# A change to a kernel

A Trainium2 kernel in raw Bass. Each change is traced through the code before it is run; then its result is given, and at the end why.

## The inputs

From the reference program:

~~~python
D_MODEL = 2048
BATCH = 1
SEQ = 256
DEPTH = 2
N_MIXERS = 2
N_GLA_LAYERS = (DEPTH + 1) // 2
N_FOX_LAYERS = DEPTH // 2
GLA_HEADS = 4
GLA_KEY_DIM = D_MODEL // 2
GLA_VAL_DIM = D_MODEL
GLA_HEAD_K = GLA_KEY_DIM // GLA_HEADS
GLA_HEAD_V = GLA_VAL_DIM // GLA_HEADS
GLA_GATE_RANK = 16
GLA_GATE_TEMP = 16.0
GLA_CHUNK = 64
GLA_IN = 2 * GLA_KEY_DIM + 2 * GLA_VAL_DIM + GLA_GATE_RANK
FOX_HEAD_DIM = 128
FOX_HEADS = D_MODEL // FOX_HEAD_DIM
FOX_BLOCK = 128
FOX_IN = 4 * D_MODEL + FOX_HEADS
D_FF = ((8 * D_MODEL + 2) // 3 + 255) // 256 * 256
RMS_EPS = 1e-6
kernel_name = "hybrid_gla_fox_interleaved"
_drawn_inputs = setup_inputs
def setup_inputs(seed: int = 0) -> dict:
    key = jax.random.key(seed)
    ks = jax.random.split(key, 17)
    f32 = jnp.float32
    def nrm(k, shape, scale):
        return jax.random.normal(k, shape, f32) * scale
    D = D_MODEL
    return {
        "x": nrm(ks[0], (BATCH, SEQ, D), 1.0),
        "norm_mix": 1.0 + nrm(ks[1], (DEPTH, D), 0.02),
        "norm_ffn": 1.0 + nrm(ks[2], (DEPTH, D), 0.02),
        "gla_w_in": nrm(ks[3], (N_GLA_LAYERS, D, GLA_IN), D ** -0.5),
        "gla_w_g2": nrm(ks[4], (N_GLA_LAYERS, GLA_GATE_RANK, GLA_KEY_DIM), GLA_GATE_RANK ** -0.5),
        "gla_b_g2": nrm(ks[5], (N_GLA_LAYERS, GLA_KEY_DIM), 0.02),
        "gla_o_gain": 1.0 + nrm(ks[6], (N_GLA_LAYERS, GLA_HEAD_V), 0.02),
        "gla_w_o": nrm(ks[7], (N_GLA_LAYERS, GLA_VAL_DIM, D), GLA_VAL_DIM ** -0.5),
        "fox_w_in": nrm(ks[8], (N_FOX_LAYERS, D, FOX_IN), D ** -0.5),
        "fox_b_f": 1.0 + nrm(ks[9], (N_FOX_LAYERS, FOX_HEADS), 0.1),
        "fox_q_gain": 1.0 + nrm(ks[10], (N_FOX_LAYERS, FOX_HEAD_DIM), 0.02),
        "fox_k_gain": 1.0 + nrm(ks[11], (N_FOX_LAYERS, FOX_HEAD_DIM), 0.02),
        "fox_w_o": nrm(ks[12], (N_FOX_LAYERS, D, D), D ** -0.5),
        "ffn_w_gate": nrm(ks[13], (DEPTH, D, D_FF), D ** -0.5),
        "ffn_w_up": nrm(ks[14], (DEPTH, D, D_FF), D ** -0.5),
        "ffn_w_down": nrm(ks[15], (DEPTH, D_FF, D), D_FF ** -0.5),
    }
def setup_inputs(seed=0):
    import zlib
    import numpy as np
    out = dict(_drawn_inputs(seed))
    spreads = {}
    factors = {'norm_ffn': 3.019,
     'gla_b_g2': 8.0,
     'gla_o_gain': 4.389,
     'fox_b_f': 36.2,
     'fox_q_gain': 32.992,
     'fox_k_gain': 34.592}
    for name, (base, spread) in spreads.items():
        noise = np.random.default_rng([zlib.crc32(name.encode()), seed]).standard_normal(out[name].shape)
        drawn = base * np.exp(spread * noise) if base else spread * noise
        out[name] = __import__('jax').numpy.asarray(drawn.astype(out[name].dtype))
    for name, factor in factors.items():
        out[name] = (out[name] * factor).astype(out[name].dtype)
    return out
~~~

## The kernel

This version passes the check below. Parts that the changes do not touch are left out, as marked.

~~~python
from contextlib import ExitStack
import numpy as np
import concourse.bass as bass
from concourse import mybir
F32 = mybir.dt.float32
F32R = mybir.dt.float32r
U32 = mybir.dt.uint32
ALU = mybir.AluOpType
ACT = mybir.ActivationFunctionType
AX = mybir.AxisListType
P = 128
Q = 32
SLOTS = 4
KC_CHUNK = 2
N = 512
# ... lines 16 to 19 left out
class Lin:
    def __init__(self, base, per=0, reg=None):
        self.base, self.per, self.reg = base, per, reg
    def __add__(self, k):
        return Lin(self.base + k, self.per, self.reg)
    def __mul__(self, k):
        return Lin(self.base * k, self.per * k, self.reg)
    def rounds(self):
        assert self.per % SLOTS == 0
        return Lin(self.base // SLOTS, self.per // SLOTS, self.reg)
    @property
    def v(self):
        return self.base if self.reg is None else self.reg * self.per + self.base
def wait(eng, sem, count):
    if count.reg is not None or count.base > 0:
        eng.wait_ge(sem, count.v)
def build(nc, x, norm_mix, norm_ffn, gla_w_in, gla_w_g2, gla_b_g2, gla_o_gain, gla_w_o,
          fox_w_in, fox_b_f, fox_q_gain, fox_k_gain, fox_w_o, w_gate, w_up, w_down, out):
    S, D = x.shape[1], x.shape[2]
# ... lines 39 to 42 left out
    FT = DFF // N
    HC = DFF // P
    HCH = HC // KC_CHUNK
# ... lines 46 to 49 left out
    GH = D // HV
# ... lines 51 to 55 left out
    C = {}
# ... lines 57 to 69 left out
    SEVEN = 4
    ORDER = [("one", 0, j) for j in range(SEVEN, SEVEN + 6)]
# ... lines 72 to 79 left out
    GU0, GU1 = 3, FT - 1
    PAIRS = 2
    GU = PAIRS * (GU1 - GU0)
    ORDER_GU = [("one", 0, j) for j in range(2, 6)] + [("seven", 0, 0), ("seven", 1, 0), ("one", 0, 6), ("one", 0, 7),
# ... lines 84 to 87 left out
    def gate_step(layer, i):
        base = layer * (GU + DT // 2 * SEVEN) - PAIRS * GU0
        return Lin(base + PAIRS * i) if isinstance(i, int) else Lin(base, PAIRS, i)
    def gate_count(layer, i, per=1):
        base = layer * (GU1 - GU0) - GU0
        return Lin((base + i) * per) if isinstance(i, int) else Lin(base * per, per, i)
    def gate_tile(layer, i):
        return Lin(layer * FT + i) if isinstance(i, int) else Lin(layer * FT, 1, i)
    def gate_chunk(c_up, i):
        return Lin(c_up + 2 * CH * i) if isinstance(i, int) else Lin(c_up, 2 * CH, i)
# ... lines 98 to 102 left out
    with ctx:
# ... lines 104 to 116 left out
        raw = sb("raw", [P, SLOTS, KC_CHUNK * N])
# ... lines 118 to 149 left out
        K = 1024
# ... lines 151 to 177 left out
        ac = at("gla_ac", [P, GH, P], 86 * K)
# ... lines 179 to 193 left out
        s_raw = [over(f"sum_raw{i}", [P, 2, 4, P], a) for i, a in enumerate(s_at)]
        s_lo = [over(f"sum_lo{i}", [P, 2, 4, P], a, F32R) for i, a in enumerate(s_at)]
# ... lines 196 to 198 left out
        g_hi = at("gate_diff_hi", [P, 4, N], 36 * K, F32R)
        g_lo = at("gate_diff_lo", [P, 4, N], 80 * K, F32R)
        g_raw, g_sum = at("gate_diff_raw", [P, 4, N], 80 * K), at("gate_product_sums", [P, 4, N], 80 * K)
        xs_hi, xs_lo = (at(f"x_sum_{i}", [P, PAIRS, 4, P], (32 + 44 * (i == "lo")) * K, F32R) for i in ("hi", "lo"))
        xs_raw = at("x_sum_raw", [P, PAIRS, 4, P], 76 * K)
        d_hi = over("diff_hi", [P, 4, N], xt_at + xt_half, F32R)
        d_lo = over("diff_lo", [P, 4, N], xt_at + 3 * xt_half, F32R)
        d_raw = over("diff_raw", [P, 4, N], xt_at + 3 * xt_half)
        u_sum = over("product_sums", [P, 4, N], xt_at + 3 * xt_half)
        c_dram = nc.dram_tensor("minus_c", [FH, S], F32, kind="Internal").ap()
        acc = ctx.enter_context(nc.psum_tensor("acc", [P, 2, TB, N], F32))
        tp = ctx.enter_context(nc.psum_tensor("tp", [P, 4, S], F32))
        wk = ctx.enter_context(nc.psum_tensor("wk", [P, 2, N], F32))
        wk4 = wk[:, :, :].rearrange("p b (f t) -> p (b f) t", t=S)
        landed = [sem(f"chunk_landed_{s}") for s in range(SLOTS)]
        hi_done, lo_done, chunk_used = sem("hi_done"), sem("lo_done"), sem("chunk_used")
# ... lines 215 to 251 left out
        diff_raw, diff_hi, diff_lo, diff_used = (sem("differences_made"), sem("differences_high"),
                                                 sem("differences_low"), sem("seven_products"))
        x_sum_raw, x_sum_hi, x_sum_lo = sem("x_sums_made"), sem("x_sums_high"), sem("x_sums_low")
        diff_part = sem("first_differences_made")
        moved = sem("squares_moved")
        p1_gate, gate_sums, gate_joined, up_joined = (sem("first_gate_product_read"), sem("gate_sums_made"),
                                                      sem("gate_joined"), sem("up_joined"))
        p1_read, u_made, x_joined = sem("first_product_read"), sem("product_sums_made"), sem("x_joined")
        seven_acc = [tp[:, 2 * i:2 * i + 2, :].rearrange("p a t -> p (a t)") for i in range(2)]             + [wk[:, i, :] for i in range(2)]
        block = ctx.enter_context(nc.Block())
        GAIN_MIX0, GAIN_MIX1, GAIN_FFN0, GAIN_FFN1, GAIN_O, BIAS_G, GAIN_QK = 0, 16, 32, 48, 64, 68, 76
        ROW_LOADS = 5
        @block.sync
        def _(sp):
            def load(src, row, col, c, j):
                slot = j % SLOTS
                wait(sp, lo_done, c + (j - SLOTS + 1))
                sp.dma_start(
                    raw[:, slot, :].rearrange("p (k n) -> p k n", n=N),
                    src[row:row + KC_CHUNK * P, bass.ds(col, N) if not isinstance(col, int) else slice(col, col + N)]
                    .rearrange("(k p) n -> p k n", p=P)).then_inc(landed[slot], 16)
            def project(src, col0, tiles, c0):
                with sp.Fori(0, tiles // 2) as i:
                    for j in range(2 * CH):
                        load(src, j % CH * KC_CHUNK * P, i * (2 * N) + (col0 + j // CH * N),
                             Lin(c0, 2 * CH, i), j)
            def swiglu(layer, c_up, c_down):
                g_up = G[f"ffn{layer}"]
                def move(t):
                    n = g_up + t
                    sp.wait_ge(turned, n + 1)
                    sp.wait_ge(tp_hi, n)
                    sp.wait_ge(tp_lo, n)
                    if t == 0:
                        sp.wait_ge(x_sum_raw, layer + 1)
                    elif t <= SEVEN // 2:
                        sp.wait_ge(sum_raw, layer * (SEVEN // 2) + t)
                    for i in range(4):
                        for j in range(4):
                            sp.dma_start(hraw[Q * j:Q * j + Q, i, :], ht_sq[Q * i:Q * i + Q, j, :]) \
                                .then_inc(moved, 16)
                plain = [("one", j // CH, j % CH) for j in range(2 * CH)]
                for i in range(FT):
                    for n, (kind, t, j) in enumerate(ORDER_GU if GU0 <= i < GU1 else plain):
                        load((w_gate, w_up)[t][layer], j * KC_CHUNK * P, i * N, gate_chunk(c_up, i), n)
                        if i and n == CH - 1:
                            move(i - 1)
                for i in range(DT // 2):
                    for n, (kind, t, j) in enumerate(ORDER):
                        load(w_down[layer], j * KC_CHUNK * P, i * (2 * N) + t * N, Lin(c_down + 2 * HCH * i), n)
                        if i == 0 and n == CH - 1:
                            move(FT - 1)
            def load_x(h):
                s = slice(h * KC_CHUNK * P, (h + 1) * KC_CHUNK * P)
                sp.dma_start(xres[:, :, s], x[0, :, s].rearrange("(b p) n -> p b n", p=P)) \
                    .then_inc(x_landed[h], 16)
            x_before = {0: (0,), 1: (1,), 2: (2,), 3: (3,), 4: (4, 5), 5: (6,), 6: (7,)}
            for j in range(2 * CH):
                for h in x_before.get(j, ()):
                    load_x(h)
                load(gla_w_in[0], j % CH * KC_CHUNK * P, j // CH * N, Lin(C["gla_in"]), j)
# ... lines 313 to 319 left out
            for b in range(TB):
                sp.wait_ge(staged, G["ffn1"] + FT + DT + b)
                sp.dma_start(out[0, b * P:(b + 1) * P, (DT - 1) * N:DT * N], stage[:, b, :]).then_inc(last_stored, 16)
            sp.wait_ge(last_stored, 16 * TB)
        @block.tensor
        def _(pe):
# ... lines 326 to 334 left out
            def tile(pair, c, off, hi, lo, chunks=CH, turn_n=None, mid=None, before=None, ready=None,
                     rows_first=False, second=ident):
                for j in range(chunks):
# ... lines 338 to 350 left out
                    slot = (c.base + off + j) % SLOTS
                    wait(pe, lo_done, c + (off + j + 1))
                    order = [(r, b) for r in range(KC_CHUNK) for b in range(TB)]
                    if rows_first and j == chunks - 1:
                        order = [(r, b) for b in range(TB) for r in range(KC_CHUNK)]
                    for r, b in order:
                        k = j * KC_CHUNK + r
                        wh = w_hi[:, slot, r * N:(r + 1) * N]
                        wl = w_lo[:, slot, r * N:(r + 1) * N]
                        o = acc[:, pair, b, :]
                        xh, xl = hi[:, k, b * P:(b + 1) * P], lo[:, k, b * P:(b + 1) * P]
                        pe.matmul(o, xh, wh, start=(k == 0), stop=False)
                        pe.matmul(o, xh, wl, start=False, stop=False)
                        last = pe.matmul(o, xl, wh, start=False, stop=(k == chunks * KC_CHUNK - 1))
                        if rows_first and j == chunks - 1 and (r, b) == (KC_CHUNK - 1, 0):
# ... lines 366 to 371 left out
            def seven_products(c, n, j, step, first, last, ends, layer):
                a, b = (c + n) % SLOTS, (c + n + 1) % SLOTS
                i, jj = j // 2, j % 2
                k = KC_CHUNK * j
                block0, block1 = slice(0, P), slice(P, S)
                upper, lower = slice(0, N), slice(N, 2 * N)
                pe.wait_ge(lo_done, c + n + 2)
                if first:
                    pe.wait_ge(sum_lo, SEVEN // 2 * (layer + 1))
                three(seven_acc[0], ht_hi[:, k, block0], ht_lo[:, k, block0], w_hi[:, a, upper], w_lo[:, a, upper],
                      first, last)
                three(acc[:, 0, 0, :], ht_hi[:, k + 1, block0], ht_lo[:, k + 1, block0], w_hi[:, a, lower],
# ... lines 384 to 394 stand in the diff
                      d_lo[:, 3, :], False, ends).then_inc(diff_used, 1)
            def gate_up(layer, c_up, i):
                c = gate_chunk(c_up, i)
                step = gate_step(layer, i)
                block0, block1 = slice(0, P), slice(P, S)
                upper, lower = slice(0, N), slice(N, 2 * N)
                for n, (kind, t, j) in enumerate(ORDER_GU):
                    a = (c.base + n) % SLOTS
                    if kind == "seven" and t == 0:
                        b, first, last = a + 1, j == 0, j == PAIRS - 1
                        k = KC_CHUNK * j
                        wait(pe, lo_done, c + (n + 2))
                        if isinstance(i, int) and first:
                            pe.wait_ge(x_sum_lo, layer + 1)
                        three(seven_acc[0], xt_hi[:, k, block0], xt_lo[:, k, block0], w_hi[:, a, upper],
                              w_lo[:, a, upper], first, last)
                        three(acc[:, 0, 0, :], xt_hi[:, k + 1, block0], xt_lo[:, k + 1, block0], w_hi[:, a, lower],
# ... lines 412 to 420 stand in the diff
                    elif kind == "one":
                        wait(pe, lo_done, c + (n + 1))
                        for r in range(KC_CHUNK):
                            for b in range(TB):
                                k = KC_CHUNK * j + r
                                rows, cols = slice(b * P, (b + 1) * P), slice(r * N, (r + 1) * N)
                                begins = r == 0 and (n == 0 or (t == 1 and b == 1 and j == PAIRS))
                                last = three(acc[:, t, b, :], xt_hi[:, k, rows], xt_lo[:, k, rows], w_hi[:, a, cols],
                                             w_lo[:, a, cols], begins, n == 2 * CH - 1 and r == KC_CHUNK - 1)
                        last.then_inc(chunk_used, 1)
            def down(c, layer, ready):
                for pp in range(DT // 2):
                    c0 = c + pp * 2 * HCH
                    for n, (kind, t, j) in enumerate(ORDER):
                        if kind == "seven":
                            if t == 0:
                                seven_products(c0, n, j, down_step(layer, pp, j), j == 0,
                                               j == SEVEN - 1, n + 1 == LAST0, layer)
                            continue
                        if pp == 0 and t == 0 and j == HCH - 2:
                            pe.wait_ge(tp_hi, ready)
                            pe.wait_ge(tp_lo, ready)
                        slot = (c0 + n) % SLOTS
                        pe.wait_ge(lo_done, c0 + n + 1)
                        ends = (t == 1 and j == HCH - 1) or n == LAST0
                        final = n == 2 * HCH - 1 and layer == 1 and pp == DT // 2 - 1
                        order = [(r, b) for r in range(KC_CHUNK) for b in range(TB)]
                        if final:
                            order = [(r, b) for b in range(TB) for r in range(KC_CHUNK)]
                        for r, b in order:
                            k = KC_CHUNK * j + r
                            rows, cols = slice(b * P, (b + 1) * P), slice(r * N, (r + 1) * N)
                            begins = r == 0 and (n == 0 or (t == 1 and b == 1 and j == SEVEN))
                            last = three(acc[:, t, b, :], ht_hi[:, k, rows], ht_lo[:, k, rows], w_hi[:, slot, cols],
                                         w_lo[:, slot, cols], begins, ends and r == KC_CHUNK - 1)
                            if final and (r, b) == (KC_CHUNK - 1, 0):
# ... lines 457 to 473 left out
            def out_and_ffn(c_o, g_o, c_up, g_up, c_down, g_down, second):
# ... lines 475 to 477 left out
                tile(0, Lin(c_up), 0, xt_hi, xt_lo, turn_n=Lin(g_up - 1))
                tile(1, Lin(c_up), CH, xt_hi, xt_lo)
                with pe.Fori(1, GU0) as i:
                    cc = Lin(c_up, 2 * CH, i)
# ... lines 482 to 484 left out
                gate_up(layer, c_up, GU0)
                with pe.Fori(GU0 + 1, GU1) as i:
                    gate_up(layer, c_up, i)
                for i in range(GU1, FT):
                    tile(0, Lin(c_up + 2 * CH * i), 0, xt_hi, xt_lo)
                    tile(1, Lin(c_up + 2 * CH * i), CH, xt_hi, xt_lo)
                pe.wait_ge(tp_hi, g_up + FT - 1)
                pe.wait_ge(tp_lo, g_up + FT - 1)
                down(c_down, int(g_down is None), g_up + FT)
            def half_turn(h):
# ... lines 495 to 500 left out
                for kk in range(KC_CHUNK):
                    for b in range(TB):
                        k = KC_CHUNK * h + kk
# ... lines 504 to 541 left out
            def level_product(m):
                kind = levels[m]
# ... lines 544 to 653 left out
        def _(ac):
            chain = [0]
            def link(ins):
                ins.then_inc(act_chain, 1)
                chain[0] += 1
                ac.wait_ge(act_chain, chain[0])
            def hi(c, j):
                slot = (c.base + j) % SLOTS
                cj = c + j
                wait(ac, landed[slot], cj.rounds() * 16 + 16)
                wait(ac, chunk_used, cj + (1 - SLOTS))
                nc.scalar.activation(w_hi[:, slot, :], raw[:, slot, :], ACT.Copy).then_inc(hi_done, 1)
# ... lines 666 to 683 left out
            def long_tail(c, off):
                with ac.Fori(0, 3) as i:
                    for j in range(SLOTS):
                        hi(Lin(c.base + off + 8, SLOTS, i), j)
                for j in range(20, HCH):
                    hi(c, off + j)
            def sums_hi(i):
                ac.wait_ge(sum_raw, i + 1)
                nc.scalar.activation(s_hi[i % (SEVEN // 2)][:, :, :, :], s_raw[i % (SEVEN // 2)][:, :, :, :],
                                     ACT.Copy).then_inc(sum_hi, 1)
            def read_p1(g):
# ... lines 695 to 702 stand in the diff
                    for n, (kind, t, j) in enumerate(ORDER):
                        if (kind, t) == ("seven", 1):
                            slot = (c0 + n) % SLOTS
                            ac.wait_ge(landed[slot], (c0 + n) // SLOTS * 16 + 16)
                            ac.wait_ge(chunk_used, c0 + n + 1 - SLOTS)
                            nc.scalar.activation(w_hi[:, slot, N:2 * N], raw[:, slot, N:2 * N],
                                                 ACT.Copy).then_inc(hi_done, 1)
                            diff_high(down_step(layer, pp, j))
                        else:
                            hi(Lin(c0), n)
                        if (pp, n) in events:
                            events[pp, n]()
            def gate_up(layer, c_up, i, silu, turn):
                c = gate_chunk(c_up, i)
                for n, (kind, t, j) in enumerate(ORDER_GU):
                    if (kind, t) == ("seven", 1):
                        slot = (c.base + n) % SLOTS
                        wait(ac, landed[slot], (c + n).rounds() * 16 + 16)
# ... lines 721 to 728 stand in the diff
                        silu()
                    if n == 14:
                        wait(ac, diff_used, gate_step(layer, i) + PAIRS)
                        nc.scalar.activation(g_sum[:, 0, :], seven_acc[0], ACT.Copy).then_inc(p1_gate, 1)
                        turn()
            def x_sums_hi(layer):
                ac.wait_ge(x_sum_raw, layer + 1)
                nc.scalar.activation(xs_hi[:, :, :, :], xs_raw[:, :, :, :], ACT.Copy).then_inc(x_sum_hi, 1)
            def squares(n, norm, t):
                src = stage[:, :, :] if n is not None else xres[:, :, t * N:(t + 1) * N]
                if n is not None:
                    ac.wait_ge(staged, n + 1)
                elif t:
                    ac.wait_ge(squared, t)
                for b in range(TB):
                    last = nc.scalar.activation(act[:, b, :], src[:, b, :], ACT.Square,
                                                accum_out=sumsq[:, norm, b, t:t + 1])
                last.then_inc(squared, 1)
            def turn_x(n, gain, t, src=tp):
                ac.wait_ge(turned, n + 1)
                for kk in range(4):
                    k = 4 * t + kk
                    last = nc.scalar.activation(xt_hi[:, k, :], src[:, kk, :], ACT.Copy,
                                                scale=gcol[:, gain + k:gain + k + 1])
                last.then_inc(tp_hi, 1)
            def turn_h(layer, n, t):
                wait(ac, moved, (t + (layer * FT + 1)) * 256)
                dst = ht_hi[:, bass.ds(t.v * 4, 4), :] if t.reg is not None else ht_hi[:, 4 * t.base:4 * t.base + 4, :]
                nc.scalar.activation(dst.rearrange("p k (b i c) -> p (k b) i c", b=TB, c=Q), HQ,
                                     ACT.Copy).then_inc(tp_hi, 1)
            def turn_y(n, t, gain):
                ac.wait_ge(turned, n + 1)
                if gain is None:
                    nc.scalar.activation(yt_hi[:, 4 * t:4 * t + 4, :], tp[:, :, :], ACT.Copy).then_inc(tp_hi, 1)
                    return
                for kk in range(4):
                    last = nc.scalar.activation(yt_hi[:, 4 * t + kk, :], tp[:, kk, :], ACT.Copy,
                                                scale=gcol[:, gain + kk:gain + kk + 1])
                last.then_inc(tp_hi, 1)
            def scaled(dst, pair, used, scale, func, done, free=None):
# ... lines 769 to 771 left out
                for b in range(TB):
                    last = nc.scalar.activation(dst(b), acc[:, pair, b, :], func,
                                                scale=scale[:, b:b + 1])
                last.then_inc(done, 1)
            def narrow_split(src, hl, which):
                ac.wait_ge(narrow_landed[which], 16)
                nc.scalar.activation(hl[:, :], src[:, :], ACT.Copy).then_inc(narrow_hi, 1)
            def narrow_read(which):
                ac.wait_ge(narrow_mm, which + 1)
                nc.scalar.activation(narrow[:, :], wk[0:R, 0, 0:S], ACT.Copy)
                nc.scalar.activation(narrow_low[:, :], wk[Q:Q + R, 0, 0:S], ACT.Copy).then_inc(narrow_out, 1)
            def out_and_ffn(c_o, g_o, c_up, g_up, c_down, g_down, norm, first, first_turn, after):
# ... lines 784 to 789 left out
                def silu(i):
                    count = i if isinstance(i, int) else 0
                    reg = i is not None and not isinstance(i, int)
                    wait(ac, chunk_used, Lin(c_up + CH, 2 * CH, i) if reg else Lin(c_up + (2 * count + 1) * CH))
# ... lines 794 to 801 left out
                tile(Lin(c_up), 0, lambda: squares(g_o + 3, norm, 3), lambda: turn_x(g_o + 3, gain, 3))
                layer = int(g_down is None)
                tile(Lin(c_up), CH, lambda: silu(None), lambda: x_sums_hi(layer))
                for i in range(1, 1 + SEVEN // 2):
                    cc = Lin(c_up + i * 2 * CH)
# ... lines 807 to 809 left out
                assert GU0 == 1 + SEVEN // 2
                def silu_joined(i, k):
                    wait(ac, gate_joined, gate_count(layer, i) + (k + 1))
# ... lines 813 to 816 left out
                gate_up(layer, c_up, GU0, lambda: None, lambda: turn_h(layer, Lin(g_up - 1 + GU0), Lin(GU0 - 1)))
                with ac.Fori(GU0 + 1, GU1) as i:
                    gate_up(layer, c_up, i, lambda: silu_joined(i, -1), lambda: turn_h(layer, Lin(g_up - 1, 1, i), Lin(-1, 1, i)))
                for i in range(GU1, FT):
                    cc = Lin(c_up + i * 2 * CH)
                    tile(cc, 0, (lambda: silu_joined(GU1, -1)) if i == GU1 else None)
# ... lines 823 to 831 left out
                down(c_down, layer, events)
            def load_narrow(dst, src, which):
                ac.wait_ge(pad_made, 1 + which)
                ac.dma_start(dst[:, 0:KC * NW].rearrange("p (k r) -> p k r", r=NW)[:, :, 0:R],
                             src.rearrange("(k p) r -> p k r", p=P)).then_inc(narrow_landed[which], 16)
# ... lines 837 to 871 left out
            c0 = Lin(C["gla_in"])
            def gla_rstd():
# ... lines 874 to 876 left out
                nc.scalar.activation(grstd[:, 1:2], wk[:, 1, 1:2], ACT.Copy).then_inc(grstd_ready, 1)
# ... lines 878 to 889 left out
            def gate_weights():
                ac.wait_ge(small_landed, 64)
                nc.scalar.activation(w_g2s[:, :], w_g2[:, :], ACT.Copy).then_inc(g2_hi, 1)
            def z_read(half):
                ac.wait_ge(z_mm, half + 1)
# ... lines 895 to 981 left out
            def scale_k(t):
# ... lines 983 to 987 left out
                nc.scalar.activation(s, s, ACT.Copy, scale=gqk[:, 0:1]).then_inc(k_scaled, 1)
# ... lines 989 to 1018 left out
            def prob_read(h0):
                for h in (h0, h0 + 1):
                    ac.wait_ge(prob_turned, h + 1)
                    src = tp[:, 2 * (h % 2):2 * (h % 2) + 2, :].rearrange("p a t -> p (a t)")
                    nc.scalar.activation(pT[:, h, :], src[:, 0:3 * P], ACT.Copy).then_inc(pT_done, 1)
# ... lines 1024 to 1048 left out
        def _(ve):
            chain = [0]
            def link(ins):
                ins.then_inc(dve_chain, 1)
                chain[0] += 1
                ve.wait_ge(dve_chain, chain[0])
            def lo(c, j):
                slot = (c.base + j) % SLOTS
                wait(ve, hi_done, c + (j + 1))
                nc.vector.tensor_tensor(w_lo[:, slot, :], raw[:, slot, :], w_hi[:, slot, :].bitcast(F32),
                                        ALU.subtract).then_inc(lo_done, 1)
            def tile(c, off, empty=None, turned_tile=None, mid=None, chunks=CH, late=None, swaps=None, after_8=None,
                     swapped_tile=None):
                for j in range(8):
                    lo(c, off + j)
# ... lines 1064 to 1075 left out
                if chunks > CH:
                    if after_8 is not None:
                        after_8()
                    with ve.Fori(0, 3) as i:
                        for j in range(SLOTS):
                            lo(Lin(c.base + off + 8, SLOTS, i), j)
                    for j in range(20, HCH):
                        lo(c, off + j)
            def add_x(n, m, pair, used, t, saved):
# ... lines 1085 to 1090 left out
                nc.vector.tensor_tensor(stage[:, :, :], acc[:, pair, :, :], xres[:, :, t * N:(t + 1) * N],
                                        ALU.add).then_inc(staged, 1)
            def turn_x(n, gain, t, src=tp):
                ve.wait_ge(tp_hi, n + 1)
                for kk in range(4):
                    k = 4 * t + kk
                    last = nc.vector.scalar_tensor_tensor(
                        out=xt_lo[:, k, :], in0=src[:, kk, :], scalar=gcol[:, gain + k:gain + k + 1],
                        in1=xt_hi[:, k, :].bitcast(F32), op0=ALU.mult, op1=ALU.subtract)
                last.then_inc(tp_lo, 1)
            QUADS = [(i, j) for i in range(4) for j in range(4)]
            def swap_h(n, first, count):
# ... lines 1103 to 1106 left out
                src = stage[:, :, :].rearrange("p b (k c) -> p b k c", c=P)
                dst = hraw[:, :, :].rearrange("p k (b t) -> p b k t", t=P)
                for i, j in QUADS[first:first + count]:
                    last = nc.vector.transpose(dst[32 * j:32 * j + 32, :, :, 32 * i:32 * i + 32],
                                               src[32 * i:32 * i + 32, :, :, 32 * j:32 * j + 32])
# ... lines 1112 to 1119 left out
            def turn_h(layer, n, t):
                wait(ve, moved, (t + (layer * FT + 1)) * 256)
                wait(ve, tp_hi, n + 1)
                s = bass.ds(t.v * 4, 4) if t.reg is not None else slice(4 * t.base, 4 * t.base + 4)
                hi, low = (h[:, s, :].rearrange("p k (b i c) -> p (k b) i c", b=TB, c=Q) for h in (ht_hi, ht_lo))
                nc.vector.tensor_tensor(low, HQ, hi.bitcast(F32), ALU.subtract).then_inc(tp_lo, 1)
            def sums(i):
                src = hraw[:, :, :].rearrange("p i (j r b c) -> p r b j i c", r=KC_CHUNK, b=TB, c=Q)
                a11, a12, a21, a22 = (src[:, r, b] for b in range(TB) for r in range(KC_CHUNK))
# ... lines 1129 to 1131 left out
                nc.vector.tensor_tensor(dst[:, 2], a11, a21, ALU.subtract)
                link(nc.vector.tensor_tensor(dst[:, 0], a21, a22, ALU.add))
                link(nc.vector.tensor_tensor(dst[:, 1], dst[:, 0], a11, ALU.subtract))
                nc.vector.tensor_tensor(dst[:, 3], a12, dst[:, 1], ALU.subtract).then_inc(sum_raw, 1)
            def sums_lo(i):
# ... lines 1137 to 1139 left out
                nc.vector.tensor_tensor(s_lo[ii][:, :, :, :], s_raw[ii][:, :, :, :], s_hi[ii][:, :, :, :].bitcast(F32),
                                        ALU.subtract).then_inc(sum_lo, 1)
            def x_sums(layer):
                both = slice(0, PAIRS * KC_CHUNK)
                link(nc.vector.tensor_tensor(hraw[:, both, :], xt_hi[:, both, :].bitcast(F32),
                                             xt_lo[:, both, :].bitcast(F32), ALU.add))
                src = hraw[:, both, :].rearrange("p (j r) (b t) -> p j r b t", r=KC_CHUNK, t=P)
                a11, a12, a21, a22 = (src[:, :, r, b, :] for b in range(TB) for r in range(KC_CHUNK))
                nc.vector.tensor_tensor(xs_raw[:, :, 2, :], a11, a21, ALU.subtract)
                link(nc.vector.tensor_tensor(xs_raw[:, :, 0, :], a21, a22, ALU.add))
                link(nc.vector.tensor_tensor(xs_raw[:, :, 1, :], xs_raw[:, :, 0, :], a11, ALU.subtract))
                nc.vector.tensor_tensor(xs_raw[:, :, 3, :], a12, xs_raw[:, :, 1, :],
                                        ALU.subtract).then_inc(x_sum_raw, 1)
            def x_sums_low(layer):
                ve.wait_ge(x_sum_raw, layer + 1)
                ve.wait_ge(x_sum_hi, layer + 1)
                nc.vector.tensor_tensor(xs_lo[:, :, :, :], xs_raw[:, :, :, :], xs_hi[:, :, :, :].bitcast(F32),
                                        ALU.subtract).then_inc(x_sum_lo, 1)
            def gate_up(layer, c_up, i, hidden, turn, swap):
                c = gate_chunk(c_up, i)
                step = gate_step(layer, i)
# ... lines 1161 to 1189 stand in the diff
                        swap()
                    if n == 14:
                        wait(ve, p1_gate, gate_count(layer, i) + 1)
                        nc.vector.tensor_tensor(g_sum[:, 2, :], seven_acc[2], g_sum[:, 0, :],
                                                ALU.add).then_inc(gate_sums, 1)
                    if n == 15:
                        wait(ve, moved, gate_tile(layer, i) * 256)
# ... lines 1197 to 1201 left out
                        nc.vector.tensor_tensor(g_sum[:, 3, :], seven_acc[1], g_sum[:, 1, :],
                                                ALU.add).then_inc(gate_sums, 1)
                        wait(ve, chunk_used, c + 10)
                        nc.vector.tensor_tensor(act[:, :, :], acc[:, 0, :, :], g_sum[:, 0:2, :],
                                                ALU.add).then_inc(gate_joined, 1)
                    if n == 15:
                        turn()
# ... lines 1209 to 1221 stand in the diff
                p1, p5, p6, p7 = seven_acc
                x = [[xres[:, b, (t + i) * N:(t + i + 1) * N] for b in range(TB)] for i in range(2)]
                u = [u_sum[:, i, :] for i in range(4)]
                if part == 0:
                    ve.wait_ge(p1_read, g + 1)
                    nc.vector.tensor_tensor(x[0][0], x[0][0], u[0], ALU.add).then_inc(x_joined, 1)
                    nc.vector.tensor_tensor(u[0], p6, u[0], ALU.add).then_inc(u_made, 1)
                elif part == 1:
# ... lines 1230 to 1232 left out
                elif part == 2:
# ... lines 1234 to 1238 left out
                    nc.vector.tensor_tensor(x[1][0], x[1][0], u[2], ALU.add).then_inc(x_joined, 1)
                    nc.vector.tensor_tensor(x[1][1], x[1][1], u[3], ALU.add).then_inc(x_joined, 1)
                    ve.wait_ge(x_joined, 4 * g + 4)
            def down(c, layer, events):
                for pp in range(DT // 2):
                    c0 = c + pp * 2 * HCH
# ... lines 1245 to 1260 stand in the diff
                            events[pp, n]()
            def turn_y(n, t, gain):
                ve.wait_ge(tp_hi, n + 1)
                if gain is None:
                    nc.vector.tensor_tensor(yt_lo[:, 4 * t:4 * t + 4, :], tp[:, :, :],
                                            yt_hi[:, 4 * t:4 * t + 4, :].bitcast(F32),
                                            ALU.subtract).then_inc(tp_lo, 1)
                    return
                for kk in range(4):
                    k = 4 * t + kk
                    last = nc.vector.scalar_tensor_tensor(
                        out=yt_lo[:, k, :], in0=tp[:, kk, :], scalar=gcol[:, gain + kk:gain + kk + 1],
                        in1=yt_hi[:, k, :].bitcast(F32), op0=ALU.mult, op1=ALU.subtract)
                last.then_inc(tp_lo, 1)
            def narrow_split(src, hl, which):
                ve.wait_ge(narrow_hi, which + 1)
                w, v = (t[:, 0:KC * NW].rearrange("p (k r) -> p k r", r=NW) for t in (src, hl))
                nc.vector.tensor_tensor(v[:, :, Q:Q + R], w[:, :, 0:R], v[:, :, 0:R].bitcast(F32),
                                        ALU.subtract).then_inc(narrow_lo, 1)
# ... lines 1280 to 1284 left out
            def out_and_ffn(c_o, g_o, c_up, g_up, c_down, g_down, m, norm, first, first_turn, saved):
# ... lines 1286 to 1294 left out
                def hidden(i):
                    wait(ve, chunk_used, Lin(c_up + (i.base + 1) * 2 * CH, i.per * 2 * CH, i.reg))
# ... lines 1297 to 1307 left out
                tile(Lin(c_up), 0, lambda: add_o(3), lambda: turn_x(g_o + 3, gain, 3))
                tile(Lin(c_up), CH, mid=lambda: x_sums(norm // 2))
                def squares(n):
                    return lambda j: squares_h(n) if j == 3 else None
                tile(Lin(c_up), 2 * CH, lambda: hidden(Lin(0)), swaps=squares(Lin(g_up)))
# ... lines 1313 to 1316 left out
                tile(Lin(c_up), 3 * CH, None, lambda: turn_sums(Lin(g_up), 0))
                x_sums_low(layer)
                for i in range(2, 1 + SEVEN // 2):
                    sums_lo(layer * (SEVEN // 2) + i - 2)
                    n = Lin(g_up - 1 + i)
                    tile(Lin(c_up + i * 2 * CH), 0, lambda: hidden(Lin(i - 1)), swaps=squares(n))
                    tile(Lin(c_up + i * 2 * CH), CH, None, lambda: turn_sums(n, i - 1))
                sums_lo(layer * (SEVEN // 2) + SEVEN // 2 - 1)
                def hidden_joined(i):
                    end = gate_chunk(c_up, i)
                    wait(ve, chunk_used, end)
                    wait(ve, gate_sums, gate_count(layer, i, 3))
# ... lines 1329 to 1332 left out
                    wait(ve, up_joined, gate_count(layer, i))
# ... lines 1334 to 1338 left out
                gate_up(layer, c_up, GU0, lambda: hidden(Lin(GU0 - 1)), lambda: turn_h(layer, Lin(g_up - 1 + GU0), Lin(GU0 - 1)),
                        lambda: squares_h(Lin(g_up - 1 + GU0)))
                with ve.Fori(GU0 + 1, GU1) as i:
                    gate_up(layer, c_up, i, lambda: hidden_joined(i), lambda: turn_h(layer, Lin(g_up - 1, 1, i), Lin(-1, 1, i)),
                            lambda: squares_h(Lin(g_up - 1, 1, i)))
                for i in range(GU1, FT):
                    cc = Lin(c_up + 2 * CH * i)
                    n = Lin(g_up - 1 + i)
                    tile(cc, 0, lambda: hidden_joined(i) if i == GU1 else hidden(Lin(i - 1)),
# ... lines 1348 to 1350 left out
                def swapped(n, pp, at):
                    for i, where in enumerate(at):
# ... lines 1353 to 1359 left out
                for t, pp, n in ((0, 0, DONE + 4), (1, 1, 2), (2, 1, DONE + 4)):
                    used = c_down + (t + 1) * HCH if t % 2 else c_down + (t // 2) * 2 * HCH + LAST0 + 1
# ... lines 1362 to 1372 left out
            c0 = Lin(C["gla_in"])
# ... lines 1374 to 1382 left out
            def swap_qk(t, first, count):
# ... lines 1384 to 1386 left out
                src = stage[:, :, :].rearrange("p b (k c) -> p b k c", c=P)
# ... lines 1388 to 1404 left out
            def narrow_T_read():
# ... lines 1406 to 1413 left out
                nc.vector.tensor_tensor(nrS[2 * Q:2 * Q + R, :], nrT[:, :], nrS[0:R, :].bitcast(F32),
                                        ALU.subtract).then_inc(nr_split, 1)
                ve.wait_ge(g2_hi, 1)
                s = slice(Q, Q + R)
                nc.vector.tensor_tensor(w_g2s[s, :], w_g2[s, :], w_g2s[s, :].bitcast(F32), ALU.subtract).then_inc(g2_lo, 1)
            def z_read(half):
                ve.wait_ge(z_mm, half + 1)
                ve.wait_ge(z_abs, half + 1)
# ... lines 1422 to 1426 left out
            def gate_u():
# ... lines 1428 to 1430 left out
                nc.vector.scalar_tensor_tensor(out=bT[:, :, :], in0=uu[:, :, :], scalar=1.0, in1=absz[:, :, :],
                                               op0=ALU.subtract, op1=ALU.subtract).then_inc(u_done, 1)
# ... lines 1433 to 1436 left out
            def running_sums():
# ... lines 1438 to 1448 left out
                nc.vector.tensor_tensor(dec[:, :, P:S], gtot[:, :, 1:2].to_broadcast([P, GF, P]), bT[:, :, P:S],
                                        ALU.subtract).then_inc(b_done, 1)
# ... lines 1451 to 1470 left out
            def keep(m):
# ... lines 1472 to 1475 left out
                if m:
                    src = wk[:, 0, :].rearrange("p (h t) -> p h t", h=GH)
# ... lines 1478 to 1535 left out
            def swap_heads(t, first):
                if first == 0:
                    ve.wait_ge(fqk_staged, t + 1)
                src = stage[:, :, :].rearrange("p b (k c) -> p b k c", c=P)
# ... lines 1540 to 1559 left out
            def minus_c():
                ve.wait_ge(la_done, 2)
                nc.vector.tensor_tensor_scan(fz[:, 1, :], fz[:, 2, :], fz[:, 0, :], 0.0, ALU.add,
                                             ALU.subtract).then_inc(c_ready, 1)
# ... lines 1564 to 1634 left out
            for b in range(TB):
# ... lines 1636 to 1638 left out
                else:
                    ve.wait_ge(chunk_used, C["down1"] + DT * HCH)
# ... lines 1641 to 1643 left out
        def _(po):
            chain = [0]
            def link(ins):
                ins.then_inc(pool_chain, 1)
                chain[0] += 1
                po.wait_ge(pool_chain, chain[0])
# ... lines 1650 to 1693 left out
            nc.gpsimd.tensor_tensor(dec[:, :, 0:P], bT[:, :, P - 1:P].to_broadcast([P, GF, P]), bT[:, :, 0:P],
                                    ALU.subtract).then_inc(d_done, 1)
# ... lines 1696 to 1739 left out
            nc.gpsimd.tensor_tensor(fz[:, 0, :], fz[:, 0, :], fz[:, 4, :], ALU.subtract).then_inc(la_done, 1)
# ... lines 1741 to 1778 left out
~~~

## The check

Each version is built for the chip and then run in the instruction-level simulator with its race detector on. The run must end, and the outputs must be finite and agree with the reference within bounds. A version can fail by a data race, a semaphore race, a deadlock, NaN or inf, wrong values, a read of memory that it has not written, or a refusal by the build. The simulator fills memory that was never written with NaN and refuses most reads of bytes that still belong to an earlier tile. The race detector takes semaphore waits and drains, with what follows from them, as order. Queue order serves between TensorE's matmuls and transposes, except in the row-tile case below; on another engine it does not order a compute instruction's write after an earlier compute instruction's read, whatever the distance. It also counts as data races, when nothing orders them, two engines on one PSUM bank and 32-partition quadrant, reads included; two matmuls from different row tiles of one tiling mode into one bank and quadrant; and two Pool instructions in which different Q7 cores both read or both write the same 16 partitions, the cores being counted from each operand's start partition. A wait on an engine's compute instruction covers its earlier compute instructions. Most reads of SBUF or PSUM bytes last written under another tensor's name are refused, padding included.

## Change 1, to the kernel above

~~~diff
--- before.py
+++ after.py
@@ -384,11 +384,12 @@
                       w_lo[:, a, lower], False, ends).then_inc(chunk_used, 1)
                 three(acc[:, 1, 0, :], s_hi[i][:, jj, 3, :], s_lo[i][:, jj, 3, :], w_hi[:, b, lower],
                       w_lo[:, b, lower], first, False).then_inc(chunk_used, 1)
-                pe.wait_ge(diff_lo, step + 1)
+                pe.wait_ge(diff_lo, 2 * step + 1)
                 three(seven_acc[1], s_hi[i][:, jj, 0, :], s_lo[i][:, jj, 0, :], d_hi[:, 0, :], d_lo[:, 0, :],
                       first, last)
                 three(seven_acc[3], s_hi[i][:, jj, 2, :], s_lo[i][:, jj, 2, :], d_hi[:, 1, :], d_lo[:, 1, :],
                       first, last)
+                pe.wait_ge(diff_lo, 2 * step + 2)
                 three(seven_acc[2], s_hi[i][:, jj, 1, :], s_lo[i][:, jj, 1, :], d_hi[:, 2, :], d_lo[:, 2, :],
                       first, last)
                 three(acc[:, 0, 1, :], ht_hi[:, k + 1, block1], ht_lo[:, k + 1, block1], d_hi[:, 3, :],
@@ -412,9 +413,10 @@
                               w_lo[:, a, lower], False, last).then_inc(chunk_used, 1)
                         three(acc[:, 1, 0, :], xs_hi[:, j, 3, :], xs_lo[:, j, 3, :], w_hi[:, b, lower],
                               w_lo[:, b, lower], first, False).then_inc(chunk_used, 1)
-                        wait(pe, diff_lo, step + (j + 1))
+                        wait(pe, diff_lo, (step + (j + 1)) * 2 + (-1))
                         three(seven_acc[1], xs_hi[:, j, 0, :], xs_lo[:, j, 0, :], g_hi[:, 0, :], g_lo[:, 0, :], first, last)
                         three(seven_acc[3], xs_hi[:, j, 2, :], xs_lo[:, j, 2, :], g_hi[:, 1, :], g_lo[:, 1, :], first, last)
+                        wait(pe, diff_lo, (step + (j + 1)) * 2)
                         three(seven_acc[2], xs_hi[:, j, 1, :], xs_lo[:, j, 1, :], g_hi[:, 2, :], g_lo[:, 2, :], first, last)
                         three(acc[:, 0, 1, :], xt_hi[:, k + 1, block1], xt_lo[:, k + 1, block1], g_hi[:, 3, :],
                               g_lo[:, 3, :], False, last).then_inc(diff_used, 1)
@@ -695,8 +697,10 @@
                 ac.wait_ge(diff_used, down_step(g // (DT // 2), g % (DT // 2), SEVEN - 1) + 1)
                 nc.scalar.activation(u_sum[:, 0, :], seven_acc[0], ACT.Copy).then_inc(p1_read, 1)
             def diff_high(step):
-                ac.wait_ge(diff_raw, step + 1)
-                nc.scalar.activation(d_hi[:, :, :], d_raw[:, :, :], ACT.Copy).then_inc(diff_hi, 1)
+                for half in range(2):
+                    two = slice(2 * half, 2 * half + 2)
+                    ac.wait_ge(diff_raw, 2 * step + 1 + half)
+                    nc.scalar.activation(d_hi[:, two, :], d_raw[:, two, :], ACT.Copy).then_inc(diff_hi, 1)
             def down(c, layer, events):
                 for pp in range(DT // 2):
                     c0 = c + pp * 2 * HCH
@@ -721,8 +725,10 @@
                         wait(ac, chunk_used, c + (n + 1 - SLOTS))
                         nc.scalar.activation(w_hi[:, slot, N:2 * N], raw[:, slot, N:2 * N],
                                              ACT.Copy).then_inc(hi_done, 1)
-                        wait(ac, diff_raw, gate_step(layer, i) + (j + 1))
-                        nc.scalar.activation(g_hi[:, :, :], g_raw[:, :, :], ACT.Copy).then_inc(diff_hi, 1)
+                        for half in range(2):
+                            two = slice(2 * half, 2 * half + 2)
+                            wait(ac, diff_raw, (gate_step(layer, i) + (j + 1)) * 2 + (half - 1))
+                            nc.scalar.activation(g_hi[:, two, :], g_raw[:, two, :], ACT.Copy).then_inc(diff_hi, 1)
                     else:
                         hi(c, n)
                     if n == 1:
@@ -1161,29 +1167,30 @@
                 sums = gate_count(layer, i, 3)
                 for n, (kind, t, j) in enumerate(ORDER_GU):
                     a = (c.base + n) % SLOTS
+                    if kind == "one" or t == 0:
+                        lo(c, n)
                     if (kind, t) == ("seven", 0):
                         b = a + 1
-                        wait(ve, landed[a], (c + n).rounds() * 16 + 16)
                         wait(ve, landed[b], (c + (n + 1)).rounds() * 16 + 16)
                         wait(ve, diff_used, step + j)
                         two = raw[:, b, :].rearrange("p (r n) -> p r n", n=N)
                         nc.vector.tensor_tensor(g_raw[:, 0:2, :], two, raw[:, a:b + 1, 0:N],
-                                                ALU.subtract).then_inc(diff_part, 1)
-                        wait(ve, diff_part, gate_count(layer, i, 2 * PAIRS) + (2 * j + 1))
+                                                ALU.subtract).then_inc(diff_raw, 1)
+                        wait(ve, diff_raw, (step + (j + 1)) * 2 + (-1))
                         nc.vector.tensor_tensor(g_raw[:, 2, :], raw[:, b, N:2 * N], g_raw[:, 0, :],
                                                 ALU.subtract).then_inc(diff_part, 1)
-                        wait(ve, diff_part, gate_count(layer, i, 2 * PAIRS) + (2 * j + 2))
+                        wait(ve, diff_part, step + (j + 1))
                         nc.vector.tensor_tensor(g_raw[:, 3, :], raw[:, a, N:2 * N], g_raw[:, 2, :],
                                                 ALU.subtract).then_inc(diff_raw, 1)
                     if (kind, t) == ("seven", 1):
                         wait(ve, hi_done, c + (n + 1))
                         nc.vector.tensor_tensor(w_lo[:, a, N:2 * N], raw[:, a, N:2 * N],
                                                 w_hi[:, a, N:2 * N].bitcast(F32), ALU.subtract).then_inc(lo_done, 1)
-                        wait(ve, diff_hi, step + (j + 1))
-                        nc.vector.tensor_tensor(g_lo[:, :, :], g_raw[:, :, :], g_hi[:, :, :].bitcast(F32),
-                                                ALU.subtract).then_inc(diff_lo, 1)
-                    else:
-                        lo(c, n)
+                        for half in range(2):
+                            pair = slice(2 * half, 2 * half + 2)
+                            wait(ve, diff_hi, (step + (j + 1)) * 2 + (half - 1))
+                            nc.vector.tensor_tensor(g_lo[:, pair, :], g_raw[:, pair, :], g_hi[:, pair, :].bitcast(F32),
+                                                    ALU.subtract).then_inc(diff_lo, 1)
                     if n == 2:
                         hidden()
                     if n == 3:
@@ -1209,13 +1216,15 @@
             def differences(c, n, step):
                 a, b = (c + n) % SLOTS, (c + n + 1) % SLOTS
                 assert b == a + 1
-                ve.wait_ge(landed[a], (c + n) // SLOTS * 16 + 16)
                 ve.wait_ge(landed[b], (c + n + 1) // SLOTS * 16 + 16)
                 if step:
                     ve.wait_ge(diff_used, step)
                 two = raw[:, b, :].rearrange("p (r n) -> p r n", n=N)
-                link(nc.vector.tensor_tensor(d_raw[:, 0:2, :], two, raw[:, a:b + 1, 0:N], ALU.subtract))
-                link(nc.vector.tensor_tensor(d_raw[:, 2, :], raw[:, b, N:2 * N], d_raw[:, 0, :], ALU.subtract))
+                nc.vector.tensor_tensor(d_raw[:, 0:2, :], two, raw[:, a:b + 1, 0:N], ALU.subtract).then_inc(diff_raw, 1)
+                ve.wait_ge(diff_raw, 2 * step + 1)
+                nc.vector.tensor_tensor(d_raw[:, 2, :], raw[:, b, N:2 * N], d_raw[:, 0, :],
+                                        ALU.subtract).then_inc(diff_part, 1)
+                ve.wait_ge(diff_part, step + 1)
                 nc.vector.tensor_tensor(d_raw[:, 3, :], raw[:, a, N:2 * N], d_raw[:, 2, :],
                                         ALU.subtract).then_inc(diff_raw, 1)
             def join(g, t, part):
@@ -1245,16 +1254,19 @@
                     for n, (kind, t, j) in enumerate(ORDER):
                         step = down_step(layer, pp, j)
                         if (kind, t) == ("seven", 0):
+                            lo(Lin(c0), n)
                             differences(c0, n, step)
-                        if (kind, t) == ("seven", 1):
+                        elif (kind, t) == ("seven", 1):
                             slot = (c0 + n) % SLOTS
                             ve.wait_ge(hi_done, c0 + n + 1)
                             nc.vector.tensor_tensor(w_lo[:, slot, N:2 * N], raw[:, slot, N:2 * N],
                                                     w_hi[:, slot, N:2 * N].bitcast(F32),
                                                     ALU.subtract).then_inc(lo_done, 1)
-                            ve.wait_ge(diff_hi, step + 1)
-                            nc.vector.tensor_tensor(d_lo[:, :, :], d_raw[:, :, :], d_hi[:, :, :].bitcast(F32),
-                                                    ALU.subtract).then_inc(diff_lo, 1)
+                            for half in range(2):
+                                pair = slice(2 * half, 2 * half + 2)
+                                ve.wait_ge(diff_hi, 2 * step + 1 + half)
+                                nc.vector.tensor_tensor(d_lo[:, pair, :], d_raw[:, pair, :], d_hi[:, pair, :].bitcast(F32),
+                                                        ALU.subtract).then_inc(diff_lo, 1)
                         else:
                             lo(Lin(c0), n)
                         if (pp, n) in events:
~~~

### Trace

1. The hunks, in order.
   - PE `seven_products`: one `diff_lo` wait becomes two, at `2 * step + 1` and `2 * step + 2`.
   - PE `gate_up`: the same split, at `(step + (j + 1)) * 2 + (-1)` and `* 2`.
   - ACT `diff_high`: `d_hi` is made in two halves, each waiting on `diff_raw` and incrementing `diff_hi`.
   - ACT `gate_up`: the same for `g_hi`.
   - DVE `gate_up`: `lo(c, n)` moves to the top of the trip, before the differences. The `landed[a]` wait goes, `diff_raw` counts two per step, `diff_part` counts one per step, and `g_lo` is made in halves.
   - DVE `differences`: the `landed[a]` wait goes, the `link` calls become `diff_raw` and `diff_part`, and the last increment of `diff_raw` stays.
   - DVE `down`: `lo(Lin(c0), n)` now precedes `differences`, and `d_lo` is made in halves.

2. PE and ACT counts. Gate layer 0, i = 3: `base = -PAIRS * GU0 = -6`, plus 6, gives step 0. For j = 0, DVE raises `diff_raw` to 1 (rows 0:2) and 2 (row 3). ACT waits `(0+1)*2 + (half-1)`, that is 1 and 2, and raises `diff_hi` to 1 and 2. DVE waits 1 and 2, and raises `diff_lo` to 1 and 2. PE waits 1, then 2. For j = 1 the values are 3 and 4. At i = 4, `gate_step` gives 2, so j = 0 uses 5 and 6. The counts agree. `down_step` stands in left-out lines; its use as a running step is consistent with `ve.wait_ge(diff_used, step)` and the old `step + 1` waits.

3. Do the products match the halves? The first two use `d_hi[:, 0, :]` and `[:, 1, :]`, the half covered by the first wait. The next two use rows 2 and 3, after the second wait. The gate version has the same rows. This closes at the two PE waits.

4. `diff_part`: one increment per step, made by the row 2 instruction. Gate waits `step + (j + 1)`, so 1, 2, then 3 at i = 4; down waits `step + 1`. Row 2 reads row 0 only after `diff_raw` reaches `2*step + 1`, and row 3 reads row 2 only after `diff_part`. Each increment in the chain comes from DVE and is waited for before the next one, so no other increment can meet these waits.

5. In-place halves. `g_raw` and `g_lo` both lie at `80 * K`. DVE writes `g_lo[:, 0:2, :]` while ACT may still read `g_raw[:, 2:4, :]`. With N = 512 fp32, a row is 2048 bytes, so the halves occupy bytes 0 to 4095 and 4096 to 8191 and do not meet. ACT's read of the first half precedes DVE's overwrite through `diff_hi`. `d_raw` and `d_lo` share `xt_at + 3 * xt_half` in the same way. Overwriting `g_hi` after PE's earlier use is ordered by `wait(ve, diff_used, step + j)` before `diff_raw`.

6. The removed `landed[a]` wait. Does anything still order the difference's read of `raw[:, a, ...]` after the DMA landed? `lo(c, n)` waits `hi_done` at `c + n + 1`. ACT's `hi` waits `landed[slot]` at `cj.rounds() * 16 + 16` before that increment. The chain DMA, ACT, DVE closes this side; `landed[b]` is still waited for directly.

7. The other side: what keeps the next DMA out of slot a until the differences have read it? The loader prints `wait(sp, lo_done, c + (j - SLOTS + 1))` and then `dma_start` into `raw[:, slot, :]`, with no other wait inside `load`. For chunk n + 4, which reuses slot a, the wait is `lo_done >= c + n + 1`. That value is exactly the increment by `lo(c, n)`. Before the change, `lo(c, n)` stood after all the difference instructions of trip n, so its completion covered them. Now it stands first.

8. Gate by hand: `ORDER_GU` has `("seven", 0, 0)` at n = 4. Take i = 3, with c aligned so that a = 0 and b = 1. DVE runs `lo(c, 4)`, and `lo_done` becomes c + 5. It then waits for `landed[1]` and `diff_used`, and only afterwards reads `raw[:, 0:2, 0:N]`, and last `raw[:, 0, N:2N]` for row 3. SP's load of chunk 8 into slot 0 waits for `lo_done >= c + 5` and is released by that first increment. Could `move(i - 1)`, issued after chunk 7, supply an order? It waits on `turned`, `tp_hi`, `tp_lo` and `sum_raw`. The printed `swap()` follows the n = 3 trip, and the `tp` counts asked for belong to the preceding turn. None of these follows the n = 4 differences.

9. Down by hand: `ORDER` begins with six `("one", 0, j)` for j = 4 to 9. The first seven pair therefore would stand at n = 6 and 7, as far as the printed prefix shows. `lo(Lin(c0), 6)` raises `lo_done` to c0 + 7; `differences` then runs three dependent instructions reading `raw` slot a, with semaphore round trips between them. The load of n = 10 into that slot waits for `c0 + 10 - 4 + 1 = c0 + 7`, already met. For pp = 1 there is no `move` in the way at all. Slot b is safe: chunk n + 5 waits for `lo_done >= c + n + 2`, made by the `("seven", 1)` trip after the differences.

10. Could `landed`, `chunk_used` or queue order close it? The loader names none of them. ACT waits for `chunk_used` before `w_hi`, but that guards `w_hi`, not `raw`. The Trainium skill's DMA page says a semaphore wait occurs on the issuing sequencer before dispatch. Here that is SP's `lo_done` wait, which carries only DVE work up to `lo(c, n)`.

11. Deadlock check: `lo(c, n)` needs ACT's `hi` for n, which precedes ACT's difference copies at n + 1. ACT then needs `diff_raw`, which DVE supplies in trip n. No cycle appears.

12. Weighing: the counts, the halves and the landing order hold. The reuse of `raw` slot a does not: a DMA write to it is unordered with DVE's later difference reads, on every seven pair. If the DMA lands early the values would also be wrong, but the missing order itself should be reported first by the race detector.

Verdict before the run: it fails with a data race (chance of passing: 4 in 100).

### Result

The version failed with a data race.

~~~text
RaceCondition: Single-core race (core 0)
WRITE(raw) without proper synchronization with prior op READ(raw) which is DVE instruction #468, but this WRITE is only synchronized with DVE instructions through #467. The current op is SDMA packets on HWDGE queue of SP (qSPDynamicHW) engines 0,1,2,3,4,5,6,7,8,9,10,11,12,13,14,15 (#240 on engine 0).
Prior Instruction I-14741 : DVE TensorTensor wait:S[chunk_landed_1]>=736 out=[dt.float32@gate_diff_raw_94_set:[[2048, 128], [1, 1024]]] in=[dt.float32@raw_set+1024:[[4096, 128], [1, 1024]], dt.float32@raw_set:[[4096, 128], [1024, 2], [1, 512]]] op=AluOpType.subtract  update:S[differences_made]++1
Current Instruction I-591 :  SP DMACopy wait:S[lo_done]>=181 out=[dt.float32@raw_set:[[4096, 128], [512, 2], [1, 512]]] in=[dt.float32@in_ffn_w_gate_dram_set+1443328:[[5632, 128], [720896, 2], [1, 512]]] queue=qSPDynamicHW mode=Copy oob_is_err=True cce_op=AluOpType.bypass single_packet=False ant_dge_precooked=True  update:S[chunk_landed_0]+=16
~~~

## Trying a fix

Steps 7 and 8 found it. `raw` read #468 waits for `chunk_landed_1` at 736, so b is chunk 181 and a is 180. `lo(c, 4)`, #467, already satisfies load 184's `lo_done` at 181. That increment must follow the differences, in `down` too, restoring direct `landed[a]` waits.

~~~diff
--- before.py
+++ after.py
@@ -1168,8 +1168,7 @@
                 for n, (kind, t, j) in enumerate(ORDER_GU):
                     a = (c.base + n) % SLOTS
-                    if kind == "one" or t == 0:
-                        lo(c, n)
                     if (kind, t) == ("seven", 0):
                         b = a + 1
+                        wait(ve, landed[a], (c + n).rounds() * 16 + 16)
                         wait(ve, landed[b], (c + (n + 1)).rounds() * 16 + 16)
                         wait(ve, diff_used, step + j)
@@ -1192,4 +1191,6 @@
                             nc.vector.tensor_tensor(g_lo[:, pair, :], g_raw[:, pair, :], g_hi[:, pair, :].bitcast(F32),
                                                     ALU.subtract).then_inc(diff_lo, 1)
+                    else:
+                        lo(c, n)
                     if n == 2:
                         hidden()
@@ -1217,4 +1218,5 @@
                 a, b = (c + n) % SLOTS, (c + n + 1) % SLOTS
                 assert b == a + 1
+                ve.wait_ge(landed[a], (c + n) // SLOTS * 16 + 16)
                 ve.wait_ge(landed[b], (c + n + 1) // SLOTS * 16 + 16)
                 if step:
@@ -1255,7 +1257,6 @@
                         step = down_step(layer, pp, j)
                         if (kind, t) == ("seven", 0):
-                            lo(Lin(c0), n)
                             differences(c0, n, step)
-                        elif (kind, t) == ("seven", 1):
+                        if (kind, t) == ("seven", 1):
                             slot = (c0 + n) % SLOTS
                             ve.wait_ge(hi_done, c0 + n + 1)
~~~

The `lo_done` increment for slot a again follows all three difference reads, so SP's wait covers them, and both landings are awaited directly. The half-by-half copies and their counts stay. What remains at risk is a fault the race hid: the in-place halves of `g_raw` and `g_lo`, or the running `diff_part` count through the left-out `down_step`. Both traced clean, so passing is likely. Chance of passing: 92 in 100.

The patched version passed the check.

The run confirms that `lo_done` after the differences orders the reload of slot a; it was not run on a chip, and the `down` hunks were not tested alone. The patch cures the fault but gives up the early `lo` and the dropped `landed[a]` waits. "must follow the differences" is too strong: a `load` wait one higher for such a slot would also do. "Both traced clean" leans on the left-out `down_step`.

## Why change 1 failed

The rule, from the check, is that a DMA write must be ordered after an earlier engine read of the same bytes by semaphore waits or drains, with what follows from them. `load` waits only on `lo_done`: `wait(sp, lo_done, c + (j - SLOTS + 1))`.

In the original passing kernel the same wait sufficed because `lo(c, n)` followed the differences.

The result on a chip can be harmed: the architecture page of the Trainium skill says engines synchronise only through semaphores, so the DMA may overwrite the weights first; whether it lands that early was not run.

The trace in hindsight. The verdict before the run was right. Steps 7 and 8 decided it. Step 10 is false in "The loader names none of them": `load` names `landed[slot]` in its `then_inc`, though its only wait is on `lo_done`, so the finding stands. Step 9's place n = 6 rests on left-out lines of `ORDER`, and no message shows the down race. Step 9 is false that three difference instructions read slot a: the second reads `raw[:, b, N:2 * N]`, so only the first and the third read slot a, and the finding stands. Step 8 is false for layer 0, which the message shows, in that DVE waits for `diff_used` at i = 3, j = 0: the count is the plain number 0, for which `wait` issues nothing; the finding stands. The patched version's pass supports the counts of steps 2 and 4 and the halves of step 5, as the check sees them; it settles nothing about the chip.

To carry over. When an instruction whose semaphore also frees a buffer slot is moved earlier on its engine, list every later read of that slot and recount whether the reloading DMA's wait still covers the last one.
